# A change to a kernel

A Trainium2 kernel in raw Bass. Each change is traced through the code before it is run; then its result is given, and at the end why.

## The inputs

From the reference program:

~~~python
D_MODEL = 1024
BATCH = 1
SEQ = 512
DEPTH = 2
DEC_BATCH = 8
DEC_SEQ = 8
PAST_LEN = 512
PAGE_SIZE = 128
N_A_LAYERS = DEPTH // 2
N_B_LAYERS = DEPTH - N_A_LAYERS
HGRN_EXPAND = 128
H_A = D_MODEL // HGRN_EXPAND
DK_A = HGRN_EXPAND
DV_A = D_MODEL // H_A
CHUNK_A = 64
H_B = 16
HD_B = D_MODEL // H_B
Q_BLOCK = 128
D_FF = 4 * D_MODEL
EPS = 1e-6
SB_BIAS_INIT = -6.0
kernel_name = 'yoco_hgrn2_stickbreaking_decoder_step'
_drawn_inputs = setup_inputs
def setup_inputs(seed: int = 0) -> dict:
    key = jax.random.key(seed)
    ks = jax.random.split(key, 24)
    f32 = jnp.float32
    n_pages = PAST_LEN // PAGE_SIZE
    n_used = DEC_BATCH * n_pages
    n_pool = n_used + max(n_used // 4, 1)
    nrm = jax.random.normal
    page_table = jax.random.permutation(ks[0], n_pool)[:n_used].reshape(DEC_BATCH, n_pages).astype(jnp.int32)
    return {
        'x_prompt': nrm(ks[1], (BATCH, SEQ, D_MODEL), f32),
        'x_sample': nrm(ks[2], (DEC_BATCH, DEC_SEQ, D_MODEL), f32),
        'state_hgrn': 0.5 * nrm(ks[3], (N_A_LAYERS, DEC_BATCH, H_A, DK_A, DV_A), f32),
        'cache_k': nrm(ks[4], (n_pool, PAGE_SIZE, H_B, HD_B), f32),
        'cache_v': nrm(ks[5], (n_pool, PAGE_SIZE, H_B, HD_B), f32),
        'page_table': page_table,
        'lb_logits': 0.5 * nrm(ks[6], (N_A_LAYERS + 1, D_MODEL), f32),
        'w_in_a': nrm(ks[7], (N_A_LAYERS, D_MODEL, 4 * D_MODEL), f32) * D_MODEL ** -0.5,
        'g_onorm_a': 1.0 + 0.02 * nrm(ks[8], (N_A_LAYERS, D_MODEL), f32),
        'w_out_a': nrm(ks[9], (N_A_LAYERS, D_MODEL, D_MODEL), f32) * D_MODEL ** -0.5,
        'w_kv': nrm(ks[10], (D_MODEL, 2 * D_MODEL), f32) * D_MODEL ** -0.5,
        'g_kv': 1.0 + 0.02 * nrm(ks[11], (D_MODEL,), f32),
        'w_q_b': nrm(ks[12], (N_B_LAYERS, D_MODEL, D_MODEL), f32) * D_MODEL ** -0.5,
        'w_out_b': nrm(ks[13], (N_B_LAYERS, D_MODEL, D_MODEL), f32) * D_MODEL ** -0.5,
        'sb_bias': SB_BIAS_INIT + 0.1 * nrm(ks[19], (N_B_LAYERS, H_B), f32),
        'w_up': nrm(ks[14], (DEPTH, D_MODEL, D_FF), f32) * D_MODEL ** -0.5,
        'w_down': nrm(ks[15], (DEPTH, D_FF, D_MODEL), f32) * D_FF ** -0.5,
        'g_mix': 1.0 + 0.02 * nrm(ks[16], (DEPTH, D_MODEL), f32),
        'g_mlp': 1.0 + 0.02 * nrm(ks[17], (DEPTH, D_MODEL), f32),
        'g_final': 1.0 + 0.02 * nrm(ks[18], (D_MODEL,), f32),
    }
def setup_inputs(seed=0):
    import zlib
    import numpy as np
    out = dict(_drawn_inputs(seed))
    spreads = {}
    factors = {'g_onorm_a': 15.601,
     'g_kv': 21.85,
     'sb_bias': 64.0,
     'g_final': 24.414,
     'g_mlp': 4.853,
     'w_q_b': 8.0,
     'w_out_b': 8.0}
    for name, (base, spread) in spreads.items():
        noise = np.random.default_rng([zlib.crc32(name.encode()), seed]).standard_normal(out[name].shape)
        drawn = base * np.exp(spread * noise) if base else spread * noise
        out[name] = __import__('jax').numpy.asarray(drawn.astype(out[name].dtype))
    for name, factor in factors.items():
        out[name] = (out[name] * factor).astype(out[name].dtype)
    return out
~~~

## The kernel

This version passes the check below. Parts that the changes do not touch are left out, as marked.

~~~python
from contextlib import ExitStack
import concourse.bass as bass
from concourse import mybir
from concourse.alu_op_type import AluOpType as ALU
ACT = mybir.ActivationFunctionType
F32 = mybir.dt.float32
F32R = mybir.dt.float32r
U32 = mybir.dt.uint32
I32 = mybir.dt.int32
P = 128
DM = 1024
NB = DM // P
# ... lines 13 to 20 left out
H_B = 16
HD = DM // H_B
NPAIR = H_B // 2
# ... lines 24 to 53 left out
    def __init__(self, sem, base=0, i=0, per=0):
        self.sem, self.base, self.i, self.per, self.k = sem, base, i, per, 0
# ... lines 56 to 63 left out
def yoco_step(nc, x_prompt, x_sample, state_hgrn, cache_k, cache_v, page_table, lb_logits, w_in_a,
# ... lines 65 to 67 left out
    with ctx:
# ... lines 69 to 92 left out
        bias_new = sb("bias_new", [P, 2, NPAIR])
# ... lines 94 to 100 left out
        row_pair = sb("row_pair", [P, NPAIR])
# ... lines 102 to 145 left out
        (kf, vf, khi, klo, qhi, qlo, kr, vr, sg, fg, pg, At1, KX) = arena(
            ar, [("kf", [P, T], F32), ("vf", [P, T], F32), ("khi", [P, SEQ], F32R), ("klo", [P, SEQ], F32R),
                 ("qhi", [P, SEQ], F32R), ("qlo", [P, SEQ], F32R), ("kr", [P, NCH, P], F32), ("vr", [P, NCH, P], F32),
                 ("sg", [P, 2, 1280], F32), ("fg", [P, 2, 512], F32), ("pg", [P, 2, 512], F32), ("At1", [P, 512], F32),
                 ("KX", [P, 4, NPAIR, 2, 32], F32)])
        (KT, sgS, fS, pS, ATp, pastO, newE, newO, QB, Oc, kvn, sN, fN, pN, dN, AN, qnew, At0) = arena(
            xa_at, [("KT", [P, 4, NPAIR, 2, 32], F32), ("sgS", [P, 512], F32), ("fS", [P, 512], F32), ("pS", [P, 513], F32),
                    ("ATp", [P, 512], F32), ("pastO", [P, NPAIR, SMP], F32), ("newE", [P, NPAIR, SMP], F32),
                    ("newO", [P, NPAIR, SMP], F32), ("QB", [P, NPAIR, 4 * NEW], F32), ("Oc", [P, P], F32),
# ... lines 155 to 161 stand in the diff
                                               ("y_rs", [P, NCH + 1], F32)])
        (nrm,) = arena(ar1, [("nrm", [P, NB, T], F32)])
        PAIR = [P, NB // 2, N_PC, HALF]
        PAIR_BYTES = 4 * PAIR[1] * PAIR[2] * PAIR[3]
        PIECE = 4 * (NB // 2) * P
        (X_hi,) = arena(xa_at, [("X_hi", PAIR, F32R)])
        (H_hi,) = arena(xb_at, [("H_hi", PAIR, F32R)])
        X_lo, H_lo = arena(ar, [("X_lo", PAIR, F32R), ("H_lo", PAIR, F32R)])
        X_f, H_f = arena(ar, [("X_f", PAIR, F32), ("H_f", PAIR, F32)])
# ... lines 171 to 240 left out
        pM, pO = pMO[:, 0, :], pMO[:, 1, :]
        F_COLS = [(0, 2 * P), (2 * P, T)]
        X_BANK = [[pL[:, 0, :], pL[:, 1, :]], [acc[1][:, 0, :], acc[1][:, 1, :]],
                  [pL[:, 0, :], pL[:, 1, :]], [pM[:], pL[:, 0, :]]]
        TB, ZB = acc[1][:, 0, :], acc[1][:, 1, :]
        ABANK = [pM, TB, pM, TB, pM]
        MB = NB - 2
        Y_BANK = [acc[0][:, 0, :], acc[1][:, 0, :], pL[:, 0, :], pL[:, 1, :], pM[:]]
# ... lines 249 to 252 left out
        def bank(G, which):
# ... lines 254 to 256 left out
            return ((pL[:, 0, 0:HALF], pL[:, 1, 0:HALF]), (pM[:, 0:HALF], pO[:, 0:HALF]))[z]["AD".index(which)]
# ... lines 258 to 261 left out
        def sem(name):
            return ctx.enter_context(nc.semaphore(name))
# ... lines 264 to 266 left out
        unit_done = sem("unit_done")
# ... lines 268 to 306 left out
        y_stored = [sem(f"y_stored{n}") for n in range(2)]
        pt_landed = sem("pt_landed")
        kv_raw = [sem(f"kv_raw{a}") for a in range(2)]
        kv_hi, kv_lo, kv_done, kv_free, kv_stored = (sem(n) for n in ("kv_hi", "kv_lo", "kv_done", "kv_free", "kv_stored"))
        rows_full, kr_done, vr_done, AV_full, AV_free = (sem(n) for n in ("rows_full", "kr_done", "vr_done", "AV_full", "AV_free"))
        k_hi, q_hi, q_new, kq_lo = (sem(n) for n in ("k_hi", "q_hi", "q_new", "kq_lo"))
        z_full, z_masked, s_done, p_done, a_done, at_full, at_free = (sem(n) for n in (
            "z_full", "z_masked", "s_done", "p_done", "a_done", "at_full", "at_free"))
        n_full, n_dve, n_act, n_pe = (sem(n) for n in ("n_full", "n_dve", "n_act", "n_pe"))
# ... lines 316 to 322 stand in the diff
                                                                              "os_full", "os_rows"))
        ao_hi = sem("ao_hi")
        block = ctx.enter_context(nc.Block())
        U_IN, U_OUT, U_MLP0 = 0, 4 * NB, 5 * NB
        U_Q = U_MLP0
        U_OB = U_Q + NB
        U_MLP1 = U_OB + NB
        U_END = U_MLP1 + NB
        X_F, X_N0, X_HG = 0, 2 * NB, 3 * NB
# ... lines 332 to 336 left out
        n_app = {"first": 0, "mix0": 2, "q": 3, "kv": 4}
# ... lines 338 to 353 left out
        def wait(engine, sem, value):
            if not isinstance(value, int) or value > 0:
                engine.wait_ge(sem, value)
        @block.sync
        def _(sp):
            def panel(s, Pn, halves, first=False):
                if not first:
# ... lines 361 to 369 left out
            def square(Pb, w):
                with sp.Fori(0, 2) as i:
# ... lines 372 to 382 left out
            panel(0, 0, [(wraw0[:, 4 * q:4 * q + 4, P:2 * P], w_in_v[:, 4 * q:4 * q + 4, 0, 0:P]) for q in range(2)], first=True)
            panel(1, 1, w_in_halves(1, 0), first=True)
            with sp.Fori(1, NB) as h:
# ... lines 386 to 408 left out
                panel(s, U_Q // 2 + 2 + s, columns(s, lambda q: w_q_v[:, 4 * q:4 * q + 4, :], 512 + 256 * s))
            def kv_weights(j, a):
                wait(sp, kv_lo, 2 * j + a - 1)
                sp.dma_start(wraw0[:, :, a * P:(a + 1) * P], w_kv_v[:, :, a, bass.ds(j * P, P)]).then_inc(kv_raw[a], 16)
            def key_page(s, g):
                page = sp.value_load(pt[0:1, bass.ds(4 * s + g, 1)], min_val=0, max_val=cache_k.shape[0] - 1)
                wait(sp, k_turned, 4 * s + g - 1)
                sp.dma_start(Kp[:, g % 2, :], cache_k[bass.ds(page, 1)].rearrange("a p h d -> p (a h d)")
                             ).then_inc(kp_landed[g % 2], 16)
# ... lines 418 to 424 stand in the diff
                for g in range(NPG):
                    page = sp.value_load(pt[0:1, bass.ds(4 * s + g, 1)], min_val=0, max_val=cache_k.shape[0] - 1)
                    if g == 0:
                        wait(sp, O_full, s)
                    sp.dma_start(Vp[:, g, :], cache_v[bass.ds(page, 1)].rearrange("a p h d -> p (a h d)")
                                 ).then_inc(vp_landed, 16)
            def kv_store(j):
                sp.wait_ge(kr_done, j + 1)
                sp.dma_start(k_out[:, :, bass.ds(j * P, P)], kr[:]).then_inc(kv_stored, 16)
                sp.wait_ge(vr_done, j + 1)
                sp.dma_start(v_out[:, :, bass.ds(j * P, P)], vr[:]).then_inc(kv_stored, 16)
                sp.wait_ge(n_dve, 6 * j + 1)
                sp.dma_start(k_sample.rearrange("s n h d -> (s n) (h d)")[:, bass.ds(j * P, P)], kvn[0:SMP, 0, :]
                             ).then_inc(kv_stored, 16)
                sp.dma_start(v_sample.rearrange("s n h d -> (s n) (h d)")[:, bass.ds(j * P, P)], kvn[0:SMP, 1, :]
                             ).then_inc(kv_stored, 16)
            def ob_weights(a):
                wait(sp, kv_lo, 2 * NPAIR + a - 1)
                if a:
                    sp.wait_ge(raw_landed[0], 8 * U_OB + 16)
                sp.dma_start(wraw0[:, :, a * P:(a + 1) * P], w_ob_v[:, :, a * P:(a + 1) * P]).then_inc(raw_landed[0], 16)
            def pages_and_weights(j, weights, more_pages):
                if more_pages:
                    key_page(j + 2, 0)
                    key_page(j + 2, 1)
                kv_store(j)
                keys_moved(j + 1, 1)
                value_pages(j + 1)
# ... lines 453 to 460 stand in the diff
            sp.wait_ge(lo_done, U_OB // 2 - 1)
            for a in range(2):
                kv_weights(0, a)
            sp.dma_start(pt[:], page_table.rearrange("s g -> (s g)").rearrange("(a n) -> a n", a=1)).then_inc(pt_landed, 16)
            sp.wait_ge(pt_landed, 16)
            sp.wait_ge(lo_done, U_OB // 2)
            key_page(0, 0)
            key_page(0, 1)
            for a in range(2):
                kv_weights(1, a)
            key_page(0, 2)
            key_page(0, 3)
            sp.wait_ge(unit_done, U_OB)
            keys_moved(0, 0)
            value_pages(0)
            keys_moved(0, 1)
            key_page(1, 0)
            key_page(1, 1)
            keys_moved(1, 0)
            key_page(1, 2)
            key_page(1, 3)
# ... lines 482 to 484 left out
            for j in range(1, NPAIR - 3):
                pages_and_weights(j, lambda a: kv_weights(j + 3, a), True)
            pages_and_weights(NPAIR - 3, ob_weights, True)
            pages_and_weights(NPAIR - 2, None, False)
            sp.wait_ge(O_full, NSEQ)
            panel(1, U_OB // 2 + 1, columns(1, lambda q: w_ob_v[:, 4 * q:4 * q + 4, :], 256))
            kv_store(NPAIR - 1)
            for s in range(2):
                panel(s, U_OB // 2 + 2 + s, columns(s, lambda q: w_ob_v[:, 4 * q:4 * q + 4, :], 512 + 256 * s))
# ... lines 494 to 514 left out
            sp.wait_ge(kv_stored, 64 * NPAIR)
            sp.wait_ge(state_stored, 32 * NB)
        @block.gpsimd
        def _(pool):
# ... lines 519 to 555 left out
            for t, w, n in ((row_head, NEW, H_B), (row_pair, 2 * NEW, NPAIR)):
# ... lines 557 to 576 left out
            def split_low(P0, P1):
                with pool.Fori(P0 // 2, P1 // 2) as i:
# ... lines 579 to 582 left out
            def weight_sums(G):
                n, w = G // N_Q0, weights(G)
                column = blocks4(outer_sums(G))[:, 1]
                def column_in():
                    if G % N_Q0 < 2:
                        pool.wait_ge(unit_done, (U_MLP0, U_MLP1)[n] - (2, 0)[G % N_Q0])
# ... lines 589 to 594 left out
                wait(pool, row_sum, 16 * G)
# ... lines 596 to 602 left out
            pool.wait_ge(lo_done, U_Q // 2 + 1)
            split_low_panel(1, U_Q // 2 + 1)
            split_low(U_Q // 2 + 2, U_OB // 2)
            def split_low_unit(a):
                cols = slice(a * P, (a + 1) * P)
                for k in range(0, 8, 4):
                    ins = pool.tensor_tensor(wlo0[:, k:k + 4, cols], wraw0[:, k:k + 4, cols],
                                             whi0[:, k:k + 4, cols].bitcast(F32), ALU.subtract)
                return ins
# ... lines 612 to 622 stand in the diff
            pool.wait_ge(lo_done, U_OB // 2 + 1)
            split_low_panel(1, U_OB // 2 + 1)
            split_low(U_OB // 2 + 2, U_MLP1 // 2)
            for G in range(N_Q0, N_Q0 + N_Q1):
                weight_sums(G)
            pool.wait_ge(lo_done, U_MLP1 // 2 + 1)
            split_low_panel(1, U_MLP1 // 2 + 1)
            split_low(U_MLP1 // 2 + 2, U_END // 2)
        @block.scalar
        def _(act):
            act.preload_act_table_set("natural_log_exp_and_others")
            def wsplit(s, Pn, n_use, first=False):
                act.wait_ge(raw_landed[s], 32 * n_use)
                if not first:
                    act.wait_ge(unit_done, 2 * Pn - 2)
# ... lines 638 to 678 left out
            wsplit(1, 1, 1, first=True)
# ... lines 680 to 690 left out
            def raw_high(G):
                act.wait_ge(raw_in[G % 2], 32 * (G // 2 + 1))
                if G in (0, N_Q0):
                    act.wait_ge(unit_done, (U_MLP0, U_MLP1)[G // N_Q0] - 2)
# ... lines 695 to 697 left out
            def corner_high(G):
                if G in (0, N_Q0):
                    act.wait_ge(unit_done, (U_MLP0, U_MLP1)[G // N_Q0])
# ... lines 701 to 703 left out
            def sums_high(G):
                act.wait_ge(sums, 2 * G + 1)
                if G in (0, N_Q0):
                    act.wait_ge(unit_done, (U_MLP0, U_MLP1)[G // N_Q0] - 2)
# ... lines 708 to 710 left out
            def last_sums_high(G):
                act.wait_ge(sums, 2 * G + 2)
                act.wait_ge(column_sum[G % 2], 32 * (G // 2 + 1))
                if G in (0, N_Q0):
                    act.wait_ge(unit_done, (U_MLP0, U_MLP1)[G // N_Q0])
# ... lines 716 to 802 left out
            def up_quad(G, call=None):
                n, c, i = place(G)
                more = G + 1 < (N_Q0, N_Q0 + N_Q1)[n]
# ... lines 806 to 814 left out
                if more:
# ... lines 816 to 821 left out
                if more:
                    sums_high(G + 1)
                copy_out(G, "D", 2, 5)
                if more:
# ... lines 826 to 947 left out
            def values(h):
                act.wait_ge(unit_done, 4 * h + 3)
# ... lines 950 to 973 left out
            def keys_T(p):
# ... lines 975 to 978 left out
                act.activation(VK[0:SMP, :, NCH, :], pM[0:SMP, 0:2 * P].rearrange("p (n d) -> p n d", d=P), ACT.Copy
                               ).then_inc(M_free, 1)
            def out_squares(p):
# ... lines 982 to 984 left out
                act.activation(oh[:, SEQ:T], pM[:, 0:SMP], ACT.Square).then_inc(o_sq, 1)
            def out_rstd(q):
# ... lines 987 to 990 left out
                act.activation(rstd[:, SEQ:T], pM[:, SMP:2 * SMP], ACT.Ln, scale=1.0 / P,
# ... lines 992 to 1002 left out
            def last_head_out():
# ... lines 1004 to 1011 left out
                act.activation(rstd[:, SEQ:T], pM[:, SMP:2 * SMP], ACT.Ln, scale=1.0 / P, bias=eps_t[:, 0:1]
# ... lines 1013 to 1073 left out
            with act.Fori(1, NB // 2) as i:
# ... lines 1075 to 1104 left out
            def kv_split(j, a):
                cols = slice(a * P, (a + 1) * P)
                act.wait_ge(kv_raw[a], 16 * j + 16)
                wait(act, kv_done, 2 * j + a - 1)
                act.activation(whi0[:, :, cols], wraw0[:, :, cols], ACT.Copy).then_inc(kv_hi, 1)
            def ob_split(a):
                cols = slice(a * P, (a + 1) * P)
                act.wait_ge(raw_landed[0], 8 * U_OB + 16 * a + 16)
                act.wait_ge(kv_done, 2 * NPAIR + a - 1)
                act.activation(whi0[:, :, cols], wraw0[:, :, cols], ACT.Copy).then_inc(hi_done if a else kv_hi, 1)
            def ob_high(m):
                act.wait_ge(AV_free, m + 1)
                act.activation(xb_hi[:, m, 0:SEQ], attn_o[:, m, 0:SEQ], ACT.Copy).then_inc(ao_hi, 1)
            def k_high(j):
                act.wait_ge(kv_free, 2 * j + 1)
                wait(act, z_full, N_G * j)
                act.activation(khi[:], kf[:, 0:SEQ], ACT.Copy).then_inc(k_hi, 1)
            def q_high(j):
                wait(act, z_full, N_G * j)
                act.activation(qhi[:], qT[:, bass.ds(j, 1), 0:SEQ].rearrange("p a t -> p (a t)"), ACT.Copy).then_inc(q_hi, 1)
            def q_new_rows(j):
                wait(act, n_full, j)
                if isinstance(j, int) and j == 0:
                    act.wait_ge(qb_zero, 2)
                for hh in range(2):
# ... lines 1130 to 1135 stand in the diff
                act.wait_ge(rows_full, 2 * j + 2)
                act.activation(vr[:], TB.rearrange("p (c f) -> p c f", f=P), ACT.Copy).then_inc(vr_done, 1)
            def new_gates(j):
                act.wait_ge(n_dve, 6 * j + 2)
                z = pM[:, 2 * P:2 * P + SMP]
                act.activation(fN[:], z, ACT.Sigmoid, scale=-SCALE, bias=bias_new[:, 1, bass.ds(j, 1)]).then_inc(n_act, 1)
                act.activation(sN[:], z, ACT.Sigmoid, scale=SCALE, bias=bias_new[:, 0, bass.ds(j, 1)]).then_inc(n_act, 1)
            def new_copies(j):
                act.wait_ge(n_pe, 2 * j + 1)
# ... lines 1145 to 1149 left out
            def gates(j, g):
                act.wait_ge(z_masked, N_G * j + g + 1)
                cols = slice(GCOL[g], GCOL[g] + GW[g])
                for hh in range(2):
                    z = pL[:, hh, 0:GW[g]]
                    wait(act, p_done, 6 * j + (2 * g + hh - 1 if g else 0))
# ... lines 1156 to 1159 left out
            def at_copy(j, b):
                wait(act, AV_full, j)
# ... lines 1162 to 1165 left out
                act.wait_ge(kq_lo, 2 * j + 2)
                act.activation(attn_o[:, bass.ds(j, 1), 0:SEQ].rearrange("p a t -> p (a t)"), pO, ACT.Copy).then_inc(AV_free, 1)
            def past_gates(s):
                act.wait_ge(zS_full, 2 * s + 2)
                wait(act, AT_full, s)
                act.activation(fS[:], ZB, ACT.Sigmoid, scale=-SCALE, bias=row_bias[:, 1:2]).then_inc(zS_sig, 1)
                act.activation(sgS[:], ZB, ACT.Sigmoid, scale=SCALE, bias=row_bias[:, 0:1]).then_inc(zS_sig, 1)
            def past_AT(s):
                wait(act, O_full, s)
# ... lines 1175 to 1180 stand in the diff
                gates(j, 1)
                at_copy(j, 0)
                at_copy(j, 1)
                gates(j, 2)
                new_copies(j)
                weights_in(0)
                past_gates(j + 1)
                at_copy(j, 2)
                k_high(j + 1)
                at_copy(j, 3)
                q_high(j + 1)
                at_copy(j, 4)
                attn_out(j)
                past_AT(j + 1)
                q_new_rows(j + 1)
# ... lines 1196 to 1203 stand in the diff
                v_rows(j)
                ob_high(3)
                gates(j, 1)
                at_copy(j, 0)
                at_copy(j, 1)
                gates(j, 2)
                new_copies(j)
                ob_high(4)
                at_copy(j, 2)
                ob_high(5)
                at_copy(j, 3)
                ob_high(6)
                at_copy(j, 4)
                wsplit(1, U_OB // 2 + 1, U_OB // 4 + 1)
                act.wait_ge(os_sum, 2)
                act.activation(xb_hi[:, :, SEQ:T], attn_o[:, :, SEQ:T], ACT.Copy).then_inc(os_hi, 1)
                attn_out(j)
                ob_high(NB - 1)
            act.preload_act_table_set("sigmoid_and_others")
            act.wait_ge(unit_done, U_OB - 2)
            for a in range(2):
# ... lines 1225 to 1234 stand in the diff
            for j in range(1, NPAIR - 2):
                pair(j, lambda a: kv_split(j + 2, a))
            pair(NPAIR - 2, ob_split)
            last_pair(NPAIR - 1)
            act.preload_act_table_set("natural_log_exp_and_others")
            act.wait_ge(kv_stored, 64 * NPAIR)
            enter_mlp(1, U_OB, n_norm["mlp1"], GMLP1)
            up_quad(N_Q0, n_norm["mlp1"])
            steady_quads(N_Q0 + 1, N_Q0 + N_Q1 - 1)
# ... lines 1244 to 1250 left out
            def last_blocks(m0, m1):
                call, ready = n_norm["final"], h_block(U_END - NB)
                for m in range(m0, m1):
                    ready(m)
                    act.activation(nrm[:, m, :], hT[:, m, :], ACT.Square).then_inc(n_sq, 1)
                    wait(act, yT_full, m - 1)
# ... lines 1257 to 1303 left out
        def _(dve):
# ... lines 1305 to 1314 left out
            dve.tensor_copy(hT[:, :, SEQ:T], pM[:].rearrange("p (m t) -> p m t", t=SMP)).then_inc(xT_read, 1)
# ... lines 1316 to 1395 left out
            def first_gate(dst, a, n, unit):
                dve.wait_ge(unit_done, unit)
# ... lines 1398 to 1406 left out
            def first_values():
                dve.wait_ge(unit_done, 3)
                dve.tensor_tensor(t2v(vT), accv(0), t2v(rstd), ALU.mult).then_inc(acc_free[0], 1)
            def forget_in(h):
                dve.wait_ge(unit_done, 4 * h + 1)
# ... lines 1412 to 1422 left out
            def query_in(h):
                dve.wait_ge(unit_done, 4 * h + 2)
# ... lines 1425 to 1432 left out
            def gate_in(p):
                dve.wait_ge(unit_done, 4 * p + 4)
# ... lines 1435 to 1497 left out
            def out_norm(q):
                dve.wait_ge(o_rs, 2 * q + 2)
                dve.tensor_tensor(oh[:, 0:SEQ], pO[:], rstd[:, 0:SEQ], ALU.mult).then_inc(o_norm, 1)
                dve.tensor_tensor(oh[:, SEQ:T], pM[:, 0:SMP], rstd[:, SEQ:T], ALU.mult).then_inc(M_free, 1)
# ... lines 1502 to 1512 left out
            def last_head_out():
# ... lines 1514 to 1521 left out
                dve.tensor_tensor(t2[:, SEQ:T], pM[:, 0:SMP], sgg[:, SEQ:T], ALU.mult).then_inc(tail_u, 1)
# ... lines 1523 to 1651 left out
            with dve.Fori(1, NB // 2) as i:
# ... lines 1653 to 1661 left out
            def sum_all(G):
                dve.wait_ge(sums, 2 * G + 1)
                if G in (0, 1, N_Q0, N_Q0 + 1):
                    dve.wait_ge(unit_done, (U_MLP0, U_MLP1)[G // N_Q0] - (2, 0)[G % N_Q0])
# ... lines 1666 to 1730 left out
            def h_add(Ub, m):
                hv = hT[:, m, :].rearrange(tok2, a=2)
                if (Ub, m) == (U_OB, 0):
                    dve.wait_ge(unit_done, Ub + 1)
                    dve.tensor_tensor(hT[:, 0, 0:SEQ], hT[:, 0, 0:SEQ], acc[0][:, 0, :], ALU.add)
                elif (Ub, m) == (U_OB, 1):
                    dve.wait_ge(ob_prompt, 1)
                    dve.tensor_tensor(hT[:, 1, 0:SEQ], hT[:, 1, 0:SEQ], acc[0][:, 1, :], ALU.add)
                    dve.wait_ge(unit_done, Ub + 2)
# ... lines 1740 to 1742 left out
                elif (Ub, m) == (U_OUT, 1):
                    dve.wait_ge(unit_done, Ub + 2)
                    dve.tensor_tensor(hT[:, 1, 0:HALF], hT[:, 1, 0:HALF], pO[:, 0:HALF], ALU.add)
                    dve.tensor_tensor(hT[:, 1, HALF:T], hT[:, 1, HALF:T], pM[:, 0:HALF], ALU.add).then_inc(acc_free[1], 1)
                    panel_low(0, U_OUT // 2 + 2)
                else:
                    res = pL[:, :, 0:HALF] if (Ub, m) in ((U_OUT, 0), (U_OB, 2)) else accv(m % 2)
                    dve.wait_ge(unit_done, Ub + m + 1)
# ... lines 1751 to 1826 left out
            def up_quad(G, call=None):
                n, c, i = place(G)
                more = G + 1 < (N_Q0, N_Q0 + N_Q1)[n]
# ... lines 1830 to 1851 left out
                if more:
# ... lines 1853 to 1855 left out
                if more:
# ... lines 1857 to 1859 left out
                if more:
# ... lines 1861 to 1865 left out
                if more:
# ... lines 1867 to 2001 left out
            def last_down(G, m0):
                more = G + 1 < N_Q0
# ... lines 2004 to 2007 left out
                if more:
# ... lines 2009 to 2023 left out
                if more:
# ... lines 2025 to 2046 left out
            dve.tensor_tensor(bias_m[:], bias_h[:], row_head[:], ALU.mult).then_inc(row_chain, 1)
            dve.wait_ge(row_chain, 1)
            dve.tensor_reduce(row_bias[:, 0:1], bias_m[:], mybir.AxisListType.X, ALU.add).then_inc(row_chain, 1)
            dve.tensor_reduce(even_odd[:], row_pair[:].rearrange("p (i e) -> p e i", e=2), mybir.AxisListType.X, ALU.add
                              ).then_inc(row_chain, 1)
            dve.tensor_scalar(bias_neg[:], bias_h[:], -1.0, None, ALU.mult).then_inc(row_chain, 1)
            for hh in range(2):
                rows = slice(64 * hh, 64 * hh + 64)
                v = bias_h[rows].rearrange("p (j h) -> p h j", h=2)[:, hh, :]
                for n, by in enumerate((1.0, -1.0)):
                    dve.tensor_scalar(bias_new[rows, n, :], v, by, None, ALU.mult).then_inc(row_chain, 1)
            dve.wait_ge(row_chain, 2)
            dve.tensor_scalar(row_bias[:, 1:2], row_bias[:, 0:1], -1.0, None, ALU.mult).then_inc(row_chain, 1)
            dve.wait_ge(state_stored, 32 * NB)
            for m in range(4):
                scaled_low(n_app["kv"], GKV, m, xb_hi, xb_lo)
            def keys_turned(s, g):
# ... lines 2064 to 2069 stand in the diff
            for m in range(NB):
                if m == NB - 2:
                    keys_turned(0, 0)
                    keys_turned(0, 1)
                dve.wait_ge(unit_done, U_Q + m + 1)
                dve.tensor_tensor(qT[:, m, :].rearrange(tok2, a=2), accv(m % 2), t2v(rstd), ALU.mult).then_inc(acc_free[m % 2], 1)
                if m < 4:
                    scaled_low(n_app["kv"], GKV, 4 + m, xb_hi, xb_lo)
            def queries(s):
                wait(dve, zS_full, 2 * s)
                for hh in range(2):
                    rows = slice(64 * hh, 64 * hh + 64)
                    dve.tensor_copy(
                        QB[rows].rearrange("p (i e) c -> p i (e c)", e=2).rearrange(
                            "p i (e c) -> p i e c", e=2)[:, :, 0, hh * NEW:(hh + 1) * NEW],
                        qT[rows, :, bass.ds(SEQ + NEW * s, NEW)].rearrange("p (i e) n -> p i e n", e=2)[:, :, 0, :]
                        ).then_inc(QB_ready, 1)
                    dve.tensor_copy(
                        QB[rows].rearrange("p (i e) c -> p i (e c)", e=2).rearrange(
                            "p i (e c) -> p i e c", e=2)[:, :, 1, (2 + hh) * NEW:(3 + hh) * NEW],
                        qT[rows, :, bass.ds(SEQ + NEW * s, NEW)].rearrange("p (i e) n -> p i e n", e=2)[:, :, 1, :]
                        ).then_inc(QB_ready, 1)
            def kv_copy(j, a):
                dve.wait_ge(kv_done, 2 * j + a + 1)
                wait(dve, rows_full, 2 * j - 1 + a)
                if a == 0:
                    wait(dve, k_hi, j)
                wait(dve, n_full, j)
                dve.tensor_tensor((kf, vf)[a][:, 0:T].rearrange(tok2, a=2), accv(0), t2v(rstd), ALU.mult).then_inc(kv_free, 1)
            def k_low(j):
                dve.wait_ge(k_hi, j + 1)
                dve.wait_ge(kv_free, 2 * j + 1)
                dve.tensor_tensor(klo[:], kf[:, 0:SEQ], khi[:].bitcast(F32), ALU.subtract).then_inc(kq_lo, 1)
            def q_low(j):
# ... lines 2104 to 2113 stand in the diff
                dve.tensor_copy(kvn[0:SMP], pM[0:SMP, 0:2 * P].rearrange("p (n f) -> p n f", f=P)).then_inc(n_dve, 1)
            def new_mask(j):
                dve.wait_ge(n_full, j + 1)
                z = pM[:, 2 * P:2 * P + SMP]
                dve.tensor_tensor(z, z, neg_s[:], ALU.add).then_inc(n_dve, 1)
            def new_products(j):
                dve.wait_ge(n_act, 5 * j + 1)
                wait(dve, n_pe, 2 * j)
                dve.tensor_tensor_scan(pN[:, 0:SMP][:, ::-1], fN[:, ::-1], ones[:, 0:1].to_broadcast([P, SMP]), 1.0,
# ... lines 2123 to 2140 left out
            def products(j, g, hh):
                dve.wait_ge(s_done, 12 * j + 4 * g + 2 * hh + 1)
                wait(dve, a_done, 6 * j + (2 * g + hh - 1 if g else 0))
# ... lines 2144 to 2154 left out
            def past_products(s):
                dve.wait_ge(zS_sig, 2 * s + 1)
                dve.tensor_tensor_scan(pS[:, 0:512][:, ::-1], fS[:, ::-1], ones[:, 0:1].to_broadcast([P, 512]), 1.0,
                                       ALU.mult, ALU.mult).then_inc(zS_dve, 1)
            def past_weights(s):
                dve.wait_ge(zS_sig, 2 * s + 2)
                dve.wait_ge(zS_dve, 2 * s + 1)
                dve.tensor_tensor(sgS[:], sgS[:], pS[:, 1:513], ALU.mult).then_inc(zS_dve, 1)
            def past_out_even(s):
                dve.wait_ge(O_full, s + 1)
                wait(dve, fin_full, s)
                dve.tensor_scalar(Oc[:], ZB[:, 0:P], even_odd[:, 0:1], None, ALU.mult).then_inc(O_dve, 1)
            def past_out_odd(s):
                dve.wait_ge(O_full, s + 1)
                dve.wait_ge(O_dve, 2 * s + 1)
                dve.scalar_tensor_tensor(out=Oc[:], in0=ZB[:, P:2 * P], scalar=even_odd[:, 1:2], in1=Oc[:], op0=ALU.mult,
                                         op1=ALU.add).then_inc(O_dve, 1)
            def past_store(s):
                dve.wait_ge(fin_full, s + 1)
                for hh in range(2):
                    rows = slice(64 * hh, 64 * hh + 64)
                    dve.tensor_copy(pastO[rows, :, bass.ds(NEW * s, NEW)],
                                    ZB[rows, 2 * P:3 * P].rearrange("p (j c) -> p j c", c=2 * NEW)[:, :, hh * NEW:(hh + 1) * NEW]
                                    ).then_inc(fin_free, 1)
            def pair(j, first, more):
                if first:
# ... lines 2181 to 2192 stand in the diff
                    past_out_even(0)
                    past_out_odd(0)
                mask(j, 1)
                weights(j, 0, 1)
                if first:
                    past_store(0)
                    keys_turned(1, 2)
                    keys_turned(1, 3)
                new_products(j)
                products(j, 1, 0)
                mask(j, 2)
                products(j, 1, 1)
                kv_copy(j + 1, 0)
# ... lines 2206 to 2211 stand in the diff
                    weights(j, 2, hh)
                past_products(j + 1)
# ... lines 2214 to 2228 stand in the diff
                dve.tensor_tensor(xb_lo[:, m, 0:SEQ], attn_o[:, m, 0:SEQ], xb_hi[:, m, 0:SEQ].bitcast(F32), ALU.subtract
                                  ).then_inc(x_ready, 1)
            def last_pair(j):
# ... lines 2232 to 2238 stand in the diff
                past_store(j)
                products(j, 0, 1)
                ob_low(2)
                weights(j, 0, 0)
                mask(j, 1)
                weights(j, 0, 1)
                new_products(j)
                ob_low(3)
                products(j, 1, 0)
# ... lines 2248 to 2258 left out
                dve.wait_ge(n_act, 5 * NPAIR)
# ... lines 2260 to 2262 left out
                dve.wait_ge(n_dve, 6 * NPAIR)
# ... lines 2264 to 2269 left out
                dve.wait_ge(kv_stored, 64 * NPAIR)
                dve.wait_ge(os_full, 1)
                dve.tensor_copy(kvn[0:SMP].rearrange("p n f -> p (n f)"), TB[0:SMP, 0:2 * P]).then_inc(os_rows, 1)
            dve.memset(QB[:], 0.0).then_inc(qb_zero, 1)
            dve.memset(qnew[:], 0.0).then_inc(qb_zero, 1)
            dve.memset(kvn[SMP:P], 0.0)
            dve.memset(AN[SMP:P], 0.0)
            dve.memset(pg[:], 1.0)
            dve.memset(pS[:, 512:513], 1.0)
            dve.memset(pN[:, SMP:SMP + 1], 1.0)
            dve.wait_ge(qb_zero, 1)
            queries(0)
# ... lines 2282 to 2294 stand in the diff
            pair(NPAIR - 2, False, False)
            last_pair(NPAIR - 1)
            enter_mlp(1, U_OB, n_norm["mlp1"])
            up_quad(N_Q0, n_norm["mlp1"])
            dve.wait_ge(n_rs, 2 * n_norm["mlp1"] + 2)
            steady_quads(N_Q0 + 1, N_Q0 + N_Q1 - 1)
            last_up(N_Q0 + N_Q1 - 1)
            def rows_out(m):
                dve.wait_ge(yT_full, m + 1)
                dve.tensor_copy(y_rows[:, 0:NCH, m * P:(m + 1) * P], pL[:, m % 2, :].rearrange("p (c f) -> p c f", f=P))
                dve.tensor_copy(y_rows[:, NCH, m * P:(m + 1) * P], (pM, pO)[m % 2][:, 0:P]).then_inc(yT_read, 1)
            for m in range(MB):
# ... lines 2307 to 2311 left out
                dve.wait_ge(unit_done, U_END - NB + m + 1)
# ... lines 2313 to 2354 left out
        def _(pe):
# ... lines 2356 to 2359 left out
            def unit_part(s, a, Pn, x_hi, x_lo, Xb, k0, k1):
# ... lines 2361 to 2369 left out
                if k1 == 8:
                    last.then_inc(unit_done, 1)
# ... lines 2372 to 2375 left out
            def square(Ub, x_hi, x_lo, Xb):
                with pe.Fori(0, 2) as i:
# ... lines 2378 to 2381 left out
            for m in range(NB):
                last = pe.transpose(pM[:, m * SMP:(m + 1) * SMP], xs_rows[:, m * P:(m + 1) * P], ident[0:SMP, 0:SMP])
# ... lines 2384 to 2404 left out
            def first_half(hf, k0, k1):
# ... lines 2406 to 2412 left out
                if (hf, k1) == (1, 8):
                    last.then_inc(unit_done, 1)
# ... lines 2415 to 2429 left out
            def second_low(k0, k1):
# ... lines 2431 to 2434 left out
                if k1 == 8:
                    last.then_inc(unit_done, 1)
# ... lines 2437 to 2487 left out
            def keys_T(p, pp):
# ... lines 2489 to 2495 left out
                pe.transpose(pM[0:SMP, 0:P], vT[:, SEQ:T], ident[:])
                pe.transpose(pM[0:SMP, P:2 * P], K[pp][:, SEQ:T], ident[:]).then_inc(M_full, 1)
# ... lines 2498 to 2511 left out
            def outputs(p, pp):
# ... lines 2513 to 2524 left out
                pe.matmul(pM[:, 0:SMP], VK[:, 0, NCH, :], As[:], start=True, stop=False)
                for n in range(NSEQ):
                    last = pe.matmul(pM[:, n * NEW:(n + 1) * NEW], St0[:, n, :], Q[pp][:, SEQ + n * NEW:SEQ + (n + 1) * NEW],
                                     start=False, stop=(n == NSEQ - 1))
                last.then_inc(M_full, 1)
            def out_sums(p):
# ... lines 2531 to 2534 left out
                pe.matmul(pM[:, SMP:2 * SMP], ones[:], oh[:, SEQ:T], start=True, stop=True).then_inc(M_full, 1)
# ... lines 2536 to 2582 left out
            def out_slice(m, k, halves, first, last, ready):
                s, a = divmod(m, 2)
                pe.wait_ge(x_ready, ready)
                for n, (w, x) in enumerate(((whi, xb_hi), (whi, xb_lo), (wlo, xb_hi))):
                    for hf, dst in halves:
                        ins = pe.matmul(dst, w[s][:, k, a * P:(a + 1) * P], x[:, k, hf * HALF:(hf + 1) * HALF],
                                        start=(first and n == 0), stop=(last and n == 2))
# ... lines 2590 to 2596 left out
            def out_fill(n0, n1):
                for n in range(n0, n1):
# ... lines 2599 to 2611 left out
                    if m > 1 and k == NB - 1:
                        ins.then_inc(unit_done, 1)
            head_products(NB - 1, 1, out_fill, [0, 2, 3, 7, 9, 11, 12, 13, 14, 16, 17, 18, 19, 19, 20, 23])
            LAST_K = [[pL[:, 0, 0:HALF], pL[:, 1, 0:HALF]], [pO[:, 0:HALF], pM[:, 0:HALF]]]
# ... lines 2616 to 2618 left out
            for m in range(2):
                out_slice(m, NB - 1, [(1, LAST_K[m][1])], True, True, X_HG + NB).then_inc(unit_done, 1)
# ... lines 2621 to 2720 left out
            def kv_fill(j, k0, k1):
                for n in range(k0, k1):
                    a, k = divmod(n, 8)
                    if k == 0:
                        wait(pe, kv_free, 2 * j + a)
# ... lines 2726 to 2734 left out
            def keys_transposed(j):
                wait(pe, at_free, N_AT * j)
                pe.wait_ge(kv_free, 2 * j + 1)
                for c in range(NCH):
                    last = pe.transpose(pM[:, c * P:(c + 1) * P], kf[:, c * P:(c + 1) * P], ident[:])
                last.then_inc(rows_full, 1)
            def new_rows(j):
                pe.wait_ge(kr_done, j + 1)
                pe.wait_ge(kv_free, 2 * j + 2)
                pe.wait_ge(q_new, 2 * j + 2)
                pe.matmul(pM[:, 2 * P:2 * P + SMP], qnew[:].rearrange("p h t -> p (h t)"), kf[:, SEQ:T], start=True, stop=True)
                pe.transpose(pM[0:SMP, 0:P], kf[:, SEQ:T], ident[:])
                pe.transpose(pM[0:SMP, P:2 * P], vf[:, SEQ:T], ident[:]).then_inc(n_full, 1)
            def values_transposed(j):
# ... lines 2749 to 2752 left out
                last.then_inc(rows_full, 1)
            def logits(j, g):
                if g == 0:
                    pe.wait_ge(kq_lo, 2 * j + 2)
                    wait(pe, s_done, 12 * j)
# ... lines 2758 to 2790 left out
                                             start=(kb == 0), stop=(kb == i))
                last.then_inc(AV_full, 1)
            def new_sums(j):
                wait(pe, AV_free, j)
                pe.wait_ge(n_dve, 6 * j + 5)
                pe.matmul(pO[:, 0:P], ones[:], dN[:], start=True, stop=True)
                pe.transpose(pO[0:SMP, P:2 * P], sN[:], ident[:]).then_inc(n_pe, 1)
            def new_values(j):
                pe.wait_ge(n_act, 5 * j + 5)
# ... lines 2800 to 2805 stand in the diff
                    for i in range(4):
                        last = pe.matmul(ZB[32 * i:32 * i + 32, 2 * P * h2:2 * P * h2 + 2 * P], QB[:, 2 * i + e, :],
                                         KT[:, :, 2 * i + e].rearrange("p a g k -> p g a k"), start=(e == 0), stop=(e == 1))
                last.then_inc(zS_full, 1)
            def past_transposed(s):
                pe.wait_ge(zS_dve, 2 * s + 2)
                wait(pe, at_free, N_AT * s - 1)
                for g in range(NPG):
                    last = pe.transpose(TB[:, g * P:(g + 1) * P], sgS[:, g * P:(g + 1) * P], ident[:])
# ... lines 2815 to 2826 left out
            def pair(j, first):
# ... lines 2828 to 2831 left out
                if first:
# ... lines 2833 to 2836 left out
                if first:
# ... lines 2838 to 2842 left out
                if first:
# ... lines 2844 to 2849 left out
                if first:
# ... lines 2851 to 2870 left out
            def ob_prompt_part(u, k):
                pe.wait_ge(x_ready, X_OB + k + 1)
                if k == 0:
                    pe.wait_ge(*((lo_done, U_OB // 2 + 1) if u else (kv_lo, 2 * NPAIR + 1)))
                    pe.wait_ge(kv_free, 2 * NPAIR)
# ... lines 2876 to 2878 left out
                if k == 7:
                    last.then_inc(ob_prompt if u else unit_done, 1)
# ... lines 2881 to 2887 left out
            def ob_samples_back():
# ... lines 2889 to 2891 left out
                last.then_inc(unit_done, 1)
# ... lines 2893 to 2926 left out
            pe.wait_ge(acc_free[0], U_OB // 2 + 1)
            kv_fill(0, 0, 2)
            pe.wait_ge(acc_free[1], U_OB // 2 + 1)
# ... lines 2930 to 2935 left out
            with pe.Fori(1, NPAIR - 1) as j:
                pair(j, False)
            last_pair(NPAIR - 1)
            pe.wait_ge(lo_done, U_OB // 2 + 2)
            pe.wait_ge(s_done, 12 * NPAIR)
            for k in range(NB):
                ins = out_slice(2, k, [(hf, pL[:, hf, 0:HALF]) for hf in range(2)], k == 0, k == NB - 1, X_OB + k + 1)
            ins.then_inc(unit_done, 1)
            unit(1, 1, U_OB // 2 + 1, xb_hi, xb_lo, X_OB)
            for s in range(2):
                panel(s, U_OB // 2 + 2 + s, xb_hi, xb_lo, X_OB)
            def rows_transposed(m):
                pe.wait_ge(hg_done, m + 1)
                wait(pe, yT_read, m - 1)
                for c, (t0, t1) in enumerate(TOK):
                    out = pL[:, m % 2, c * P:(c + 1) * P] if c < NCH else (pM, pO)[m % 2][:, 0:P]
# ... lines 2952 to 3048 left out
~~~

## The check

Each version is built for the chip and then run in the instruction-level simulator with its race detector on. The run must end, and the outputs must be finite and agree with the reference within bounds. A version can fail by a data race, a semaphore race, a deadlock, NaN or inf, wrong values, a read of memory that it has not written, or a refusal by the build. The simulator fills memory that was never written with NaN and refuses most reads of bytes that still belong to an earlier tile.

## Change 1, to the kernel above

~~~diff
--- before.py
+++ after.py
@@ -155,7 +155,7 @@
                     ("kvn", [P, 2, P], F32), ("sN", [P, SMP], F32), ("fN", [P, SMP], F32), ("pN", [P, SMP + 1], F32),
                     ("dN", [P, P], F32), ("AN", [P, P], F32), ("qnew", [P, 2, SMP], F32), ("At0", [P, 4, 512], F32)])
         At = [At0[:, 0, :], At0[:, 1, :], At0[:, 2, :], At0[:, 3, :], At1[:]]
-        N_MOVE = 16 * 16
+        N_MOVE = 16 * 8
         Kp, Vp = arena(slot1_at, [("Kp", [P, 2, DM], F32), ("Vp", [P, NPG, DM], F32)])
         TOK = [(c * P, c * P + P) for c in range(NCH)] + [(T - P, T)]
         y_rows, hg, y_rs = arena(xa_at, [("y_rows", [P, NCH + 1, DM], F32), ("hg", [P, 2, T], F32),
@@ -316,7 +316,7 @@
         row_chain, qb_zero, QB_ready = sem("row_chain"), sem("qb_zero"), sem("QB_ready")
         kp_landed = [sem(f"kp_landed{n}") for n in range(2)]
         vp_landed = sem("vp_landed")
-        k_turned, k_moved = sem("k_turned"), sem("k_moved")
+        k_turned, k_moved, k_moved_2 = sem("k_turned"), sem("k_moved"), sem("k_moved_2")
         zS_full, zS_dve, zS_sig, AT_full, AT_done, O_full, O_dve, fin_full, fin_free = (sem(n) for n in (
             "zS_full", "zS_dve", "zS_sig", "AT_full", "AT_done", "O_full", "O_dve", "fin_full", "fin_free"))
         os_sum, os_lo, os_hi, ob_prompt, os_full, os_rows = (sem(n) for n in ("os_sum", "os_lo", "os_hi", "ob_prompt",
@@ -418,7 +418,7 @@
             def keys_moved(s, h):
                 sp.wait_ge(k_turned, 4 * s + 2 * h + 2)
                 wait(sp, zS_full, 2 * s + h)
-                for a in range(4):
+                for a in range(2):
                     for b in range(4):
                         sp.dma_start(KT[32 * b:32 * b + 32, a], KX[32 * a:32 * a + 32, b]).then_inc(k_moved, 16)
             def value_pages(s):
@@ -453,8 +453,8 @@
                 if weights:
                     weights(0)
                 if more_pages:
+                    key_page(j + 2, 2)
                     keys_moved(j + 2, 0)
-                    key_page(j + 2, 2)
                     key_page(j + 2, 3)
                 if weights:
                     weights(1)
@@ -612,11 +612,26 @@
             def kv_low(j, a):
                 pool.wait_ge(kv_hi, 2 * j + a + 1)
                 split_low_unit(a).then_inc(kv_lo, 1)
+            def keys_moved(s, h):
+                pool.wait_ge(k_turned, 4 * s + 2 * h + 2)
+                wait(pool, zS_full, 2 * s + h)
+                for a in range(2, 4):
+                    for b in range(4):
+                        pool.dma_start(KT[32 * b:32 * b + 32, a], KX[32 * a:32 * a + 32, b]).then_inc(k_moved_2, 16)
             kv_low(0, 0)
             kv_low(0, 1)
-            with pool.Fori(1, NPAIR) as j:
-                for a in range(2):
-                    kv_low(j, a)
+            pool.wait_ge(unit_done, U_OB)
+            keys_moved(0, 0)
+            keys_moved(0, 1)
+            kv_low(1, 0)
+            keys_moved(1, 0)
+            kv_low(1, 1)
+            for j in range(NPAIR - 2):
+                keys_moved(j + 1, 1)
+                kv_low(j + 2, 0)
+                keys_moved(j + 2, 0)
+                kv_low(j + 2, 1)
+            keys_moved(NPAIR - 1, 1)
             kv_low(NPAIR, 0)
             pool.wait_ge(hi_done, U_OB // 2)
             split_low_unit(1).then_inc(lo_done, 1)
@@ -1130,6 +1145,10 @@
                     rows = slice(64 * hh, 64 * hh + 64)
                     act.activation(qnew[rows, hh, :], qT[rows, bass.ds(j, 1), SEQ:T].rearrange("p a t -> p (a t)"), ACT.Copy
                                    ).then_inc(q_new, 1)
+            def k_rows(j):
+                wait(act, kv_stored, 64 * j)
+                act.wait_ge(rows_full, 2 * j + 1)
+                act.activation(kr[:], pM.rearrange("p (c f) -> p c f", f=P), ACT.Copy).then_inc(kr_done, 1)
             def v_rows(j):
                 wait(act, kv_stored, 64 * j)
                 wait(act, AV_full, j)
@@ -1175,6 +1194,7 @@
                 act.wait_ge(AT_full, s + 1)
                 act.activation(ATp[:], TB, ACT.Copy).then_inc(AT_done, 1)
             def pair(j, weights_in):
+                k_rows(j)
                 gates(j, 0)
                 new_gates(j)
                 v_rows(j)
@@ -1196,8 +1216,9 @@
                 weights_in(1)
             def last_pair(j):
                 act.wait_ge(kv_done, 2 * NPAIR)
-                for m in range(2):
-                    ob_high(m)
+                ob_high(0)
+                k_rows(j)
+                ob_high(1)
                 gates(j, 0)
                 ob_high(2)
                 new_gates(j)
@@ -1225,10 +1246,10 @@
                 kv_split(0, a)
             q_new_rows(0)
             act.wait_ge(row_chain, 9)
-            past_gates(0)
             kv_split(1, 0)
             k_high(0)
             q_high(0)
+            past_gates(0)
             past_AT(0)
             kv_split(1, 1)
             pair(0, lambda a: kv_split(2, a))
@@ -2064,6 +2085,7 @@
                 dve.wait_ge(kp_landed[g % 2], 32 * s + 16 * (g // 2) + 16)
                 if g % 2 == 0:
                     wait(dve, k_moved, N_MOVE * (2 * s + g // 2))
+                    wait(dve, k_moved_2, N_MOVE * (2 * s + g // 2))
                 dve.transpose(KX[:, :, :, g % 2, :].rearrange("p b j k -> p j b k"),
                               Kp[:, g % 2, :].rearrange("p (j b k) -> p j b k", b=4, k=32)).then_inc(k_turned, 1)
             dve.wait_ge(n_rs, 2 * n_norm["mix1"] + 2)
@@ -2104,10 +2126,6 @@
                 dve.wait_ge(q_hi, j + 1)
                 dve.tensor_tensor(qlo[:], qT[:, bass.ds(j, 1), 0:SEQ].rearrange("p a t -> p (a t)"),
                                   qhi[:].bitcast(F32), ALU.subtract).then_inc(kq_lo, 1)
-            def k_rows(j):
-                wait(dve, kv_stored, 64 * j)
-                dve.wait_ge(rows_full, 2 * j + 1)
-                dve.tensor_copy(kr[:], pM.rearrange("p (c f) -> p c f", f=P)).then_inc(kr_done, 1)
             def new_rows(j):
                 dve.wait_ge(n_full, j + 1)
                 wait(dve, n_pe, 2 * j)
@@ -2181,12 +2199,11 @@
                     k_low(0)
                     q_low(0)
                 mask(j, 0)
-                k_rows(j)
+                if not first:
+                    past_store(j)
                 products(j, 0, 0)
                 new_rows(j)
                 new_mask(j)
-                if not first:
-                    past_store(j)
                 products(j, 0, 1)
                 weights(j, 0, 0)
                 if first:
@@ -2206,6 +2223,9 @@
                 weights(j, 1, 0)
                 weights(j, 1, 1)
                 new_out(j)
+                if more:
+                    keys_turned(j + 2, 0)
+                    keys_turned(j + 2, 1)
                 for hh in range(2):
                     products(j, 2, hh)
                 for hh in range(2):
@@ -2214,15 +2234,13 @@
                 past_weights(j + 1)
                 if more:
                     queries(j + 2)
-                    keys_turned(j + 2, 0)
-                    keys_turned(j + 2, 1)
                 k_low(j + 1)
                 q_low(j + 1)
+                past_out_even(j + 1)
+                past_out_odd(j + 1)
                 if more:
                     keys_turned(j + 2, 2)
                     keys_turned(j + 2, 3)
-                past_out_even(j + 1)
-                past_out_odd(j + 1)
                 kv_copy(j + 1, 1)
             def ob_low(m):
                 dve.wait_ge(ao_hi, m + 1)
@@ -2232,7 +2250,6 @@
                 ob_low(0)
                 mask(j, 0)
                 ob_low(1)
-                k_rows(j)
                 products(j, 0, 0)
                 new_rows(j)
                 new_mask(j)
@@ -2282,13 +2299,13 @@
             keys_turned(0, 2)
             keys_turned(0, 3)
             kv_copy(0, 0)
+            dve.wait_ge(row_chain, 3)
+            past_products(0)
+            past_weights(0)
+            queries(1)
+            kv_copy(0, 1)
             keys_turned(1, 0)
             keys_turned(1, 1)
-            dve.wait_ge(row_chain, 3)
-            queries(1)
-            past_products(0)
-            past_weights(0)
-            kv_copy(0, 1)
             pair(0, True, True)
             with dve.Fori(1, NPAIR - 2) as j:
                 pair(j, False, True)
@@ -2800,6 +2817,7 @@
                 pe.matmul(pO[:, 3 * P:4 * P], kvn[:, 1, :], AN[:], start=True, stop=True).then_inc(n_pe, 1)
             def past_logits(s, h2):
                 pe.wait_ge(k_moved, N_MOVE * (2 * s + h2 + 1))
+                pe.wait_ge(k_moved_2, N_MOVE * (2 * s + h2 + 1))
                 pe.wait_ge(QB_ready, 4 * s + 4)
                 wait(pe, fin_free, 2 * s)
                 for e in range(2):
~~~

### Trace

1. The diff in order.
 - `N_MOVE` goes from 256 to 128.
 - Semaphore `k_moved_2` is new.
 - SP `keys_moved` issues `a` 0..1 only.
 - SP issues `key_page(j + 2, 2)` before `keys_moved(j + 2, 0)`.
 - Pool gains `keys_moved` for `a` 2..3; its `kv_low` loop is unrolled around it.
 - `k_rows` (pM to `kr`) moves from DVE to ACT, in `pair` and `last_pair`.
 - ACT start-up runs `past_gates(0)` after `q_high(0)`.
 - DVE `keys_turned` waits on both semaphores.
 - DVE `past_store`, the `keys_turned` calls and `past_out_*` change place, and so does the start-up order.
 - PE `past_logits` waits on both semaphores.

2. Counts. Each half is 2 × 4 DMAs of 16 per queue, so 128 on each semaphore, which equals `N_MOVE`. Together the queues cover `a` 0..3 and `b` 0..3, all of KT. `past_logits(0,0)` waits 128 on both, `past_logits(3,1)` 1024, `past_logits(7,1)` 2048. The totals are 16 halves × 128 = 2048. They agree.

3. Can two halves be in flight on one semaphore, so that a partial count is met by the wrong half? The Trainium skill's DMA page warns of that. `keys_moved(s,1)` waits `k_turned` 4s+4, and `keys_turned(s,2)` first waits for both semaphores at 128·(2s+1). `keys_moved(s+1,0)` likewise follows `keys_turned(s+1,0)`, which waits 128·(2s+2) on both. Each half is complete on both queues before either queue issues the next, so the mixed count cannot arise.

4. KT overwrite: does Pool have its own guard? `wait(pool, zS_full, 2 * s + h)` demands that every earlier `past_logits` has finished reading. KT's first use overlays `X_hi`; Pool has `pool.wait_ge(unit_done, U_OB)`, the same wait SP makes. KX bytes read by Pool are written by `keys_turned`, counted by `k_turned`. The operands are 32-partition SBUF slices with the partition in dim 0, legal for a gpsimd DMA.

5. Pool order. After `kv_low(0,1)`: moves (0,0), (0,1), `kv_low(1,0)`, move (1,0), `kv_low(1,1)`. Trip j=0: move (1,1), `kv_low(2,0)`, move (2,0), `kv_low(2,1)`. Trip 5: move (6,1), `kv_low(7,0)`, move (7,0), `kv_low(7,1)`; then move (7,1) and `kv_low(8,0)`. Every unit 0..15 and then 16 appears once in order, so `kv_lo` keeps its meaning.

6. Does a Pool move block a `kv_low` that the move needs? Move (1,0) needs `k_turned` 6, now after DVE `kv_copy(0,1)`, which needs `kv_done` 2; that rests on the first two `kv_lo` counts, already made. Move (j+1,1) needs `zS_full` 2j+3 from `past_logits(j+1,0)`, which needs move (j+1,0), `queries(j+1)` and `past_store(j)`, all issued earlier. SP `kv_weights(j+3,0)` needs `kv_lo` 2j+5, which follows move (j+1,1); SP issues its own (j+1,1) before that wait. At the tail, `ob_weights(1)` needs `kv_lo` 16, that is `kv_low(7,1)`, ahead of Pool's move (7,1). No cycle appears in the printed order.

7. SP swap. `key_page(j+2,2)` waits `k_turned` 4j+9, meaning page 0 of that sequence has been read from slot 0. The following `keys_moved(j+2,0)` waits 4j+10. Both come from the two moved `keys_turned` calls and neither needs page 2.

8. Earlier `keys_turned(j+2,0)`, now before `products(j,2,hh)`. It needs both moves (j+1,1), so SP must get past `kv_store(j)`: `kr_done`, `vr_done` and `n_dve` 6j+1 all come before. The moves then need `zS_full` 2j+3. Could PE issue `past_logits(j+1,0)` behind a transpose that needs `weights(j,2,hh)`? ACT runs `past_gates(j+1)`, which needs both logits, between `at_copy(j,1)` and `at_copy(j,2)`, which suggests an early place. PE's `pair` body is left out, so the exact order is not shown; no printed line makes a cycle.

9. `k_rows` on ACT. `rows_full` 2j+1 orders the PE transposes before the read of pM. PE `new_rows` waits `kr_done` j+1 before rewriting pM, and SP stores `kr` after the same count. ScalarE may read PSUM and write SBUF. `kv_stored` 64·j precedes the new write to `kr`.

10. The removed DVE `wait(dve, kv_stored, 64 * j)` also covered `kvn`, which the sample stores read and DVE `new_rows` rewrites. Is that write now unordered? DVE `new_rows(j)` waits `n_full` j+1; PE raises it after `kr_done` j+1; ACT raises that after `kv_stored` 64·j. At j=1: 64, then `kr_done` 2, then `n_full` 2, then the write. The chain holds for j=7 too, since ACT `last_pair` calls `k_rows`.

11. `kf` reuse: `kv_copy(j+1,0)` names `rows_full` 2j+1, `k_hi` j+1 and `n_full` j+1 itself, so it never leaned on `k_rows`.

12. Does ACT block at `k_rows(j)` ahead of `gates(j,0)`? `keys_transposed(j)` waits `at_free` 5j (taking `N_AT` as the five `ABANK` entries) and `kv_free` 2j+1, both from earlier work. A cycle would need PE to issue group-1 logits before the key transposes; the left-out body does not show that. In `last_pair`, `ob_high(0)` needs `AV_free` 1 and `ob_high(1)` follows `k_rows(7)`; PE's order there is also left out.

13. `past_store(j)` earlier. It waits `fin_full` j+1, which follows `past_out_odd(j)` in the previous DVE pair. PE `new_rows`, if ahead of that product, needs `kr_done`, `kv_free` and `q_new`; with `k_rows` on ACT none needs the DVE of this pair. So moving it ahead of `products(j,0,0)` adds no printed cycle.

14. Start-up. ACT `kv_split(1,0)` needs `kv_done` 1 and `k_high(0)` needs `kv_free` 1; DVE makes `kv_copy(0,0)` before `past_products(0)`, and made it before that in the old order too. `q_high(0)` reads `qT`, ordered by `qb_zero` 2 in `q_new_rows(0)`, which DVE signals after its `qT` writes. `row_chain` 9 still precedes `past_gates(0)`. `queries(1)` retains `zS_full` 2.

15. Tail of `pair`. `past_out_even(j+1)` needs `O_full` j+2, with `value_pages(j+1)` issued by SP before `weights(0)`. It needs nothing from `keys_turned(j+2,2)`, and that call needs only move (j+2,0), whose `zS_full` 2j+4 already preceded `past_products(j+1)`.

16. Weighing. No race or count error was found; the riskiest access is DVE's rewrite of `kvn` without its own store wait, closed by `pe.wait_ge(kr_done, j + 1)` behind ACT's `wait(act, kv_stored, 64 * j)`. What remains is a possible deadlock through the unseen PE order in steps 8 and 12. The forecast is a pass.

Verdict before the run: it passes the check (chance of passing: 77 in 100).

### Result

The version passed the check. It also gave the right result on a Trainium2 chip.

## Why change 1 passed

A near version deadlocked:

~~~text
DeadlockException: Deadlock detected!
simulate(): machine quiescent with 10 timeline(s) still parked — deadlock:
  Core 0: ACT waits for PE, PE waits for PL, PL waits for ACT.
  The program has branches, so an instruction said to be still to come may never run.
  Core 0: ACT is stuck at I-3803 (Activation, kernel.py:1190): zS_full (Sem240) is 1 and must be >= 2. PE I-16501 (Matmult, kernel.py:2825) would add 1, but comes 8 instructions after I-16493, where PE is stuck; 4 more instructions would add to it.
[cut]
~~~

From that version to this one:

~~~diff
--- before.py
+++ after.py
@@ -623,6 +623,6 @@
             pool.wait_ge(unit_done, U_OB)
             keys_moved(0, 0)
+            keys_moved(0, 1)
             kv_low(1, 0)
-            keys_moved(0, 1)
             keys_moved(1, 0)
             kv_low(1, 1)
@@ -1247,8 +1247,8 @@
             q_new_rows(0)
             act.wait_ge(row_chain, 9)
-            past_gates(0)
             kv_split(1, 0)
             k_high(0)
             q_high(0)
+            past_gates(0)
             past_AT(0)
             kv_split(1, 1)
~~~

The near version breaks at start-up, where Pool now carries both `kv_low` and half of the key moves in one in-order stream. `kv_low(1,0)` waits `kv_hi` 3. ACT's `kv_split(0, a)` calls give 2, and the third comes from `kv_split(1, 0)`.

In the near version ACT ran `past_gates(0)` first, which waits `zS_full` 2. PE's `past_logits(0,1)` gives that second count only after `k_moved_2` reaches 256. Pool's `keys_moved(0, 0)` supplies 128; the other 128 stood behind `kv_low(1, 0)`. That closes ACT to PE to Pool to ACT, as the message says, with `zS_full` at 1 and 2 needed. The message does not print the waits at which PE and Pool stood; these are likely the `k_moved_2` and `kv_hi` waits.

Here `keys_moved(0, 1)` comes before `kv_low(1, 0)`. It needs only `k_turned` 4 and `zS_full` 1, neither of which needs `kv_split(1, 0)`. ACT also runs `kv_split(1, 0)` before `past_gates(0)`. By the code the Pool move alone opens this cycle. Whether the ACT move alone does is not shown: `kv_split(1, 0)` also waits `kv_done` 1, and PE's start-up order around `past_logits(0,1)` is left out. Neither move alone is run.

The kernel before the change had `past_gates(0)` first too, but SP issued all moves, so no move stood behind `kv_low(1, 0)` on Pool. The rule is from the code and the message.

The trace in hindsight. The forecast was right, but its reasons only partly reach the risk. Step 15 says too much with "needs only move (j+2, 0)": `keys_turned(j+2,2)` also waits on `kp_landed` for page 2, which SP requests ahead of that move, so its conclusion stands. Step 5 lists the safe Pool order and step 14 the ACT order, yet neither joins them: `kv_low(1,0)` needs `kv_hi` 3, and `past_gates(0)` needs `zS_full` 2 through `k_moved_2` 256. Step 6 asked whether a move holds up a `kv_low`, and missed the reverse at start-up. Step 16 names `kvn`, whose chain in step 10 recounts correctly (64, then `kr_done` 2, then `n_full` 2).

Steps 8 and 12 rested on left-out PE bodies and a guessed `N_AT`, and step 6 partly on the unprinted `kv_fill` wait. The passing run settles their deadlock doubts for the simulator; the chip run also gave the right result.

To carry over. When DMAs move onto an engine that also does other work in order, follow each of its waits at start-up to the engine that signals it, and check that this signal does not stand behind a wait for a DMA queued later on the first engine.
